# A change to a kernel

A Trainium2 kernel in Tile. Each change is traced through the code before it is run; then its result is given, and at the end why.

## The inputs

From the reference program:

~~~python
D_MODEL = 1024
BATCH = 1
SEQ = 512
DEPTH = 2
CHUNK = 64
HEAD_DIM = 64
NORM_EPS = 1e-6
D_RWKV = D_MODEL // 2
N_RWKV_HEADS = D_RWKV // HEAD_DIM
D_CONV = D_MODEL // 2
CONV_WIDTH = 31
LORA_DECAY = 64
LORA_ICLR = 64
LORA_GATE = 128
GN_EPS = 1e-5 * HEAD_DIM
CONV_LN_EPS = 1e-5
COLS_RWKV = 3 * D_RWKV + LORA_DECAY + LORA_ICLR + LORA_GATE
COLS_A = COLS_RWKV + 2 * D_CONV
N_FOX_HEADS = D_MODEL // HEAD_DIM
D_FOX = N_FOX_HEADS * HEAD_DIM
COLS_C = 4 * D_FOX + N_FOX_HEADS
Q_BLOCK = 128
D_FF = 2816
N_A_LAYERS = (DEPTH + 1) // 2
N_C_LAYERS = DEPTH // 2
GRID_W = 64
ROPE_THETA = 10000.0
EPS = 1e-6
MLA_HEADS = 6
MLA_NOPE = 64
MLA_ROPE = 32
MLA_V = 64
MLA_Q_RANK = 256
MLA_KV_RANK = 128
GQA_HEADS = 6
GQA_KV_HEADS = 2
GQA_DIM = 64
GMLP_GROUPS = 4
GMLP_DIM = 64
GMLP_CHUNK = 128
W_A = MLA_HEADS * MLA_V
W_B = GQA_HEADS * GQA_DIM
W_C = GMLP_GROUPS * GMLP_DIM
D_MIX = W_A + W_B + W_C
D_IN = 1568
MEM_TOKENS = 256
MEM_HEADS = 4
MEM_DIM = 128
CONV_W = 3
def setup_inputs(seed=0):
    out = dict(first_inputs(seed))
    for name, value in second_inputs(seed + 1).items():
        if name != "x":
            out[name + "_2"] = value
    return out
def setup_inputs(seed=0):
    import zlib
    import numpy as np
    out = dict(_drawn_inputs(seed))
    spreads = {}
    factors = {'a_lnx_g': 5.072,
     'c_q_norm_g': 7.198,
     'c_k_norm_g': 7.938,
     'mla_q_norm_2': 8.0,
     'gqa_q_norm_2': 8.0,
     'gqa_k_norm_2': 8.0,
     'gmlp_v_norm_2': 5.163,
     'gmlp_b_s_2': 5.412,
     'mem_x_norm_2': 8.0,
     'mem_kv_norm_2': 8.0,
     'ffn_conv_b_2': 8.0}
    for name, (base, spread) in spreads.items():
        noise = np.random.default_rng([zlib.crc32(name.encode()), seed]).standard_normal(out[name].shape)
        drawn = base * np.exp(spread * noise) if base else spread * noise
        out[name] = __import__('jax').numpy.asarray(drawn.astype(out[name].dtype))
    for name, factor in factors.items():
        out[name] = (out[name] * factor).astype(out[name].dtype)
    return out
~~~

## The kernel

This version passes the check below. Parts that the changes do not touch are left out, as marked.

~~~python
from contextlib import ExitStack, contextmanager
import numpy as np
import concourse.bass as bass
import concourse.tile as tile
from concourse import mybir
F32 = mybir.dt.float32
F32R = mybir.dt.float32r
I32 = mybir.dt.int32
AF = mybir.ActivationFunctionType
ALU = mybir.AluOpType
AX = mybir.AxisListType
PSUM = bass.MemoryType.PSUM
S = 512
D = 1024
KT = D // 128
# ... lines 16 to 18 left out
MT = 256
CH = 64
GK = 6
DECAY_C = float(np.exp(-0.5))
class Weights:
# ... lines 24 to 33 left out
    def add(self, name, w, tiles, kfirst=GK):
        kt = w.shape[0] // 128
# ... lines 36 to 49 left out
    def add_rows(self, name, w):
        kt, n = w.shape[0] // 128, w.shape[1]
        per = max(1, 1024 // n)
        wc = w.reshape(kt, 128, n).transpose(1, 0, 2)
        self.plan[name] = (kt, n, [(k, min(per, kt - k)) + self._put(wc[:, k:k + per]) for k in range(0, kt, per)])
    def flat(self):
        return np.concatenate(self.parts)
# ... lines 57 to 59 left out
        self.at = {}
        self.n = 0
    def add(self, name, a):
        a = np.asarray(a, dtype=np.float32)
        if a.ndim == 1:
            p = min(128, a.size)
            a = a.reshape(-1, p).T
        full = np.zeros((128, a.shape[1]), np.float32)
        full[:a.shape[0]] = a
        self.at[name] = (self.n, a.shape[1], a.shape[0])
        self.cols.append(full)
        self.n += a.shape[1]
    def array(self):
        return np.ascontiguousarray(np.concatenate(self.cols, axis=1))
def _cols(a, b):
    return np.arange(a, b)
def _tiles(a, b, w=128):
    return [np.arange(i, min(i + w, b)) for i in range(a, b, w)]
GQA_ORDER = [0, 3, 1, 4, 2, 5]
def _rope_table(d_rot):
    n = d_rot // 4
    inv = (np.float32(10000.0) ** (-np.arange(n, dtype=np.float32) / np.float32(n))).astype(np.float32)
    t = np.arange(S)
    row = (t // 64).astype(np.float32)
    col = (t % 64).astype(np.float32)
    ang = np.concatenate([row[:, None] * inv, col[:, None] * inv], axis=-1)
    c = np.repeat(np.cos(ang), 2, axis=1).T
    s = np.repeat(np.sin(ang), 2, axis=1).T.copy()
    s[0::2] *= -1.0
    return c.astype(np.float32), s.astype(np.float32)
# ... lines 90 to 105 stand in the diff
        for r in (0, 32, 64, 96):
            sel[r + h, h] = 1.0
    cc.add("sel", sel)
def layout(inp):
    a = {k: np.asarray(v) for k, v in inp.items()}
    W, V, V2, C = Weights(), Columns(), Columns(), Columns()
    ffn_tiles = []
    for i in range(FT):
        ffn_tiles += [_cols(i * 128, (i + 1) * 128), _cols(DFF + i * 128, DFF + (i + 1) * 128)]
    out_tiles = _tiles(0, D)
    def ffn1(l, s):
        gu = np.concatenate([a["ffn_w_gate"][l, s], a["ffn_w_up"][l, s]], axis=1)
        W.add(f"gu{l}{s}", gu, ffn_tiles)
        W.add(f"dn{l}{s}", a["ffn_w_down"][l, s], out_tiles, 0)
    for l in range(DEPTH):
        for i in range(6):
# ... lines 122 to 132 stand in the diff
    for nm in ("a_decay_base", "a_iclr_base", "a_k_k", "a_k_a", "a_lnx_g", "a_lnx_b", "b_conv_b", "b_ln_g", "b_ln_b"):
        V.add(nm, a[nm][0])
    V.add("a_r_k", a["a_r_k"][0].reshape(-1))
    V.add("convw", a["b_conv_w"][0].T.reshape(4, 128, 31).transpose(1, 0, 2).reshape(128, 124))
    V2.add("lora", np.concatenate([a["a_decay_up"][0], a["a_iclr_up"][0]], axis=0))
    V2.add("gate_up", a["a_gate_up"][0])
    ffn1(0, 1)
    ffn1(1, 0)
    W.add("c_f", a["c_w_in"][0], [_cols(4096, 4112)], 0)
# ... lines 142 to 176 left out
        for nm in ("mix_norm_2", "mem_x_norm_2", "mem_kv_norm_2", "ffn_norm_2", "mla_q_norm_2", "mla_kv_norm_2"):
# ... lines 178 to 189 left out
    c64, s64 = _rope_table(64)
    c32, s32 = _rope_table(32)
    T = Columns()
# ... lines 193 to 206 left out
    return arrays, dict(W=W.plan, V=V.at, V2=V2.at, C=C.at, T=T.at, nv=V.n, nc=C.n)
NLE = "natural_log_exp_and_others"
ETH = "exp_and_others"
class Build:
    def __init__(self, ctx, tc, ap, meta, out, upto=None):
        self.tc, self.nc, self.ap, self.m, self.out = tc, tc.nc, ap, meta, out
        self.upto = upto
        pool = lambda n, b, **k: ctx.enter_context(tc.tile_pool(name=n, bufs=b, **k))
        self.constp = pool("const", 1)
        self.xp = pool("xp", 1)
        self.up = pool("up", 16)
# ... lines 218 to 223 stand in the diff
    @contextmanager
    def sbuf(self, name, wb=2):
        with self.tc.tile_pool(name=name, bufs=1, reuse_waits="tile") as p:
            if not self.sbs:
                self.wb = wb
            self.sbs.append(p)
            yield p
            self.sbs.pop()
    @contextmanager
    def psum(self, **tags):
        with self.tc.tile_pool(name="ps", bufs=1, space=PSUM, reuse_waits="tile") as p:
            old = getattr(self, "psp", None), getattr(self, "psb", None)
            self.psp, self.psb = p, tags
            yield
            self.psp, self.psb = old
    def T(self, tag, bufs, dt=F32, shape=(S,), pool=None):
        return (pool or self.sbs[-1]).tile([128, *shape], dt, tag=tag, name=tag, bufs=bufs)
    def U(self, dt=F32R):
        return self.up.tile([128, S], dt, tag="u", name="u")
    def P(self, tag="mm"):
        return self.psp.tile([128, S], F32, tag=tag, name=tag, bufs=self.psb[tag])
    def sm(self):
        return self.smp.tile([128, 16], F32, tag="s", name="s")
    def load_const(self):
# ... lines 248 to 254 stand in the diff
    def cload(self, pool, src, nm):
        o, n, _ = self.m[{"const": "C", "small": "V2", "rope": "T"}[src]][nm]
        t = pool.tile([128, n], F32, name=f"c_{nm}", tag=f"c_{nm}")
        self.nc.gpsimd.dma_start(out=t, in_=self.ap[src][:, o:o + n])
        return t
    def v(self, nm, i=0, p=128, p0=0):
        o = self.m["V"][nm][0] + i
        return self.vec[p0:p0 + p, o:o + 1]
    def tt(self, out, a, b, op):
        self.nc.vector.tensor_tensor(out=out, in0=a, in1=b, op=op)
    def mul(self, out, a, b):
        self.tt(out, a, b, ALU.mult)
    def add(self, out, a, b):
        self.tt(out, a, b, ALU.add)
    def sub(self, out, a, b):
        self.tt(out, a, b, ALU.subtract)
    def pmul(self, out, a, b):
        self.nc.gpsimd.tensor_tensor(out=out, in0=a, in1=b, op=ALU.mult)
    def padd(self, out, a, b):
        self.nc.gpsimd.tensor_tensor(out=out, in0=a, in1=b, op=ALU.add)
    def ts(self, out, a, s1, s2, op0, op1=None):
        kw = {} if op1 is None else {"op1": op1}
        self.nc.vector.tensor_scalar(out=out, in0=a, scalar1=s1, scalar2=s2, op0=op0, **kw)
    def stt(self, out, a, s, b, op0, op1):
        self.nc.vector.scalar_tensor_tensor(out=out, in0=a, scalar=s, in1=b, op0=op0, op1=op1)
    def act(self, out, a, f, scale=1.0, bias=None, accum=None):
# ... lines 281 to 287 left out
        elif f in (AF.Exp, AF.Ln, AF.Tanh):
# ... lines 289 to 293 left out
    def cp(self, out, a, scale=1.0):
        self.act(out, a, AF.Copy, scale=scale)
    def mm(self, ps, l, r, start, stop):
        self.nc.tensor.matmul(ps, l, r, start=start, stop=stop)
# ... lines 298 to 301 left out
    def tr(self, ps, a):
        k = a.shape[0]
        self.nc.tensor.transpose(ps, a, self.ident[:k, :k])
# ... lines 305 to 307 left out
    def split_u(self, src):
        hi, lo = self.U(), self.U()
        self.split(src, hi, lo)
        return hi, lo
# ... lines 312 to 314 left out
        hi, lo = (self.T(t, self.wb, F32R, (1024,), self.sbs[0]) for t in ("wh", "wl"))
# ... lines 316 to 318 left out
    def lin(self, name, u, consume, n=S, korder=None):
        kt, groups = self.m["W"][name]
# ... lines 321 to 345 left out
    def linear(self, *a, **k):
        for _ in self.lin(*a, **k):
            pass
    def linear_rows(self, name, u, blocks, consume):
        kt, n, pcs = self.m["W"][name]
        pss = [self.P() for _ in blocks]
        for k0, nk, off, sz in pcs:
# ... lines 353 to 357 left out
        for b, ps in zip(blocks, pss):
            consume(b, ps)
    def newton(self, v, w):
        nc = self.nc
        y, t = self.sm(), self.sm()
        v, y, t = v[:, :w], y[:, :w], t[:, :w]
        self.ts(y.bitcast(I32), v.bitcast(I32), -0.5, 0x5F1FFFF9, ALU.mult, ALU.add)
        for k, c in ((0.703952253, 2.38924456), (0.5 * (1 + 3.2e-7), 3.0)):
            self.mul(t, y, y)
            self.stt(t, t, -k, v, ALU.mult, ALU.mult)
            self.stt(y, t, k * c, y, ALU.add, ALU.mult)
        return y
    def rsqrt_cols(self, groups, scale, eps, heads=1, n=S, op=ALU.add):
        ps = self.P("z")
# ... lines 372 to 383 left out
    def spread(self, y, heads=1, n=S):
        z = self.P("z")
        m = 128 // heads
        for b in range(n // 128):
            for h in range(heads):
                c = b * heads + h
                self.mm(z[h * m:h * m + m, b * 128:(b + 1) * 128], y[:, c:c + 1].to_broadcast([128, m]), self.ident, True, True)
        return z
    def rstd(self, accs, n_el, eps=1e-6, n=S, out=None):
        y = self.rsqrt_cols([accs], 1.0 / n_el, eps, n=n)[0]
        z = self.spread(y, n=n)
        r = out if out is not None else self.rp.tile([128, S], F32, tag="r", name="r")
        self.cp(r[:, :n], z[:, :n])
        return r, y
    def squares(self, tiles, n=S):
        acc, n_acc = None, 0
# ... lines 400 to 412 left out
        u, acc = [], None
# ... lines 414 to 431 left out
        R, self.rt = self.rstd([acc], D)
        return u, R
    def post_norm(self, name, u, gname, half, falloc, korder=None):
        f, acc = [], []
# ... lines 436 to 449 left out
        self.linear(name, u, consume, korder=korder)
        r, _ = self.rstd(acc, D)
# ... lines 452 to 457 left out
        def consume(m, ps, w):
            self.add(self.x[m], ps, self.x[m])
        self.linear(name, u, consume, korder=korder)
# ... lines 461 to 481 left out
    def ffn2(self, l):
        nc = self.nc
        with self.sbuf("ffn", 3), self.psum(mm=7, z=1):
            u, R = self.pre_norm(f"ffn_norm_2{l}")
            h, st = [], {}
            def consume(m, ps, w):
# ... lines 488 to 496 left out
                if m % 2 == 0:
                    sg = self.T("sg", 2)
# ... lines 499 to 507 left out
    def probs(self, passes, q0, n, causal, pbufs):
# ... lines 509 to 516 left out
        nm = self.sm()
# ... lines 518 to 523 left out
    def attend(self, passes, T, v, consume):
        pn = [self.probs(passes, qb * 128, T, False, 8) for qb in range(4)]
        o = self.P("o")
        nb = T // 128
# ... lines 528 to 535 left out
    def attend2(self, heads, causal, out, scale=1.0):
        nc = self.nc
        for half in range(2):
            qs = (2 * half, 2 * half + 1)
            nk = 2 * half + 2 if causal else 4
            pn = [[self.probs(ps, qb * 128, (qb + 1) * 128 if causal else 512, causal, 6) for qb in qs] for ps, _ in heads]
            o = self.P("o")
            for e in range(2):
                for kp in range(0, nk, 2):
# ... lines 545 to 556 left out
                    self.split(t[:, c0:], hi[:, c0:], lo[:, c0:])
                    for j, kb in enumerate((kp + 1, kp)):
                        for n, x in enumerate((hi, lo)):
                            self.mm(o[:, e * 256:e * 256 + 256], heads[e][1](kb), x[:, j * 256:j * 256 + 256],
                                    kp == 0 and j == 0 and n == 0, kp + 2 == nk and j == 1 and n == 1)
            lo = self.T("ol", 2)
            self.cp(lo[0:64], o[64:128], scale=scale)
            for e in range(2):
                c = slice(e * 256, e * 256 + 256)
# ... lines 566 to 871 stand in the diff
            sq = self.T("sq", 2)
            self.act(sq, q, AF.Square)
            sqs.append([sq])
        for q, g, y in zip(qs, gs, self.rsqrt_cols(sqs, 1.0 / 64, 1e-6, 2)):
            self.stt(q, q, g, self.spread(y, 2), ALU.mult, ALU.mult)
    def mixer_c(self, upd):
        nc, tc = self.nc, self.tc
        with self.sbuf("c") as ph:
            self.causal = self.cload(ph, "const", "causal")
            sel = self.cload(ph, "const", "sel")
# ... lines 882 to 884 left out
            og, vt = [], {}
            with self.psum(mm=6, z=2):
                u, R = self.pre_norm("g12", upd)
# ... lines 888 to 894 left out
                st = {"rt": self.rt}
                self.linear_rows("c_v0", u, range(4), consume_v(0))
                def fgate(m, ps, w):
# ... lines 898 to 911 left out
                    for i in range(4):
                        r0 = 64 * (1 - i % 2)
                        self.cp(K2[i][r0:r0 + 16], t)
                    hi = K2[1][0:16].bitcast(F32)
                    for i in range(4):
                        r0 = 64 * (1 - i % 2) + 32
# ... lines 918 to 920 left out
            with self.psum(s=3, t=2, o=1, mm=1, z=1):
                st = {}
                def consume(m, ps, w):
# ... lines 924 to 975 left out
        r, _ = self.rstd([self.squares(tiles)], n_el)
# ... lines 977 to 1212 left out
        st = {"upd": None, "pre": None}
# ... lines 1214 to 1219 left out
        steps = [
            lambda: ffn(0, 0, "g00", "g01"),
            lambda: mix(self.mixer_ab),
            lambda: ffn(0, 1, "g04", "g05"),
            lambda: ffn(1, 0, "g10", "g11"),
            lambda: mix(self.mixer_c),
# ... lines 1226 to 1237 left out
        lo, hi = self.upto if self.upto else (0, len(steps))
# ... lines 1239 to 1255 left out
~~~

## The check

Each version is built for the chip and then run in the instruction-level simulator with its race detector on. The run must end, and the outputs must be finite and agree with the reference within bounds. A version can fail by a data race, a semaphore race, a deadlock, NaN or inf, wrong values, a read of memory that it has not written, or a refusal by the build. The simulator fills memory that was never written with NaN and refuses most reads of bytes that still belong to an earlier tile. Tile gives a tile its slot at its first write; tiles of one tag take their slots in the order in which the code first writes them, while other ready work may be reordered; a deadlock over slots is found when the kernel is built.

## Change 1, to the kernel above

~~~diff
--- before.py
+++ after.py
@@ -90,16 +90,15 @@
 def _constants(cc):
     j = np.arange(128)[:, None]
     t = np.arange(128)[None, :]
-    same = (j // CH) == (t // CH)
-    su = (same & (j < t)).astype(np.float32)
-    ui = (same & (j <= t)).astype(np.float32)
     cc.add("ident", np.eye(128, dtype=np.float32))
-    cc.add("i2", np.concatenate([np.eye(64, dtype=np.float32)] * 2, axis=0))
-    cc.add("bones", same.astype(np.float32))
-    cc.add("gmask", np.concatenate([su, ui, su, ui], axis=1))
-    for s in (1, 2, 4, 8, 16, 32):
-        m = ((j // (2 * s)) == (t // (2 * s))) & ((j // s) % 2 == 0) & ((t // s) % 2 == 1)
-        cc.add(f"lev{s}", m.astype(np.float32))
+    cc.add("bones", (j // CH == t // CH).astype(np.float32))
+    r, q = np.arange(CH)[:, None], np.arange(CH)[None, :]
+    su, ui, on = (r < q).astype(np.float32), (r <= q).astype(np.float32), np.ones((CH, CH), np.float32)
+    cc.add("gm", np.block([[on, ui, ui, su], [su, ui, ui, on]]))
+    q = np.arange(64)[None, :]
+    r = j % 64
+    cc.add("m16", ((r // 32 == q // 32) & (r // 16 % 2 == 1) & (q // 16 % 2 == 0)).astype(np.float32))
+    cc.add("bm", (r // 16 == q // 16).astype(np.float32))
     cc.add("causal", np.where(j >= t, 0.0, -1e30).astype(np.float32))
     sel = np.zeros((128, 16), np.float32)
     for h in range(16):
@@ -122,11 +121,11 @@
             V.add(f"g{l}{i}", a["norm_gains"][l, i])
     ffn1(0, 0)
     ab = [_cols(1536, 1664), _cols(1664, 1792)]
-    for i in range(4):
-        ab += [_cols(2304 + i * 128, 2432 + i * 128), _cols(1792 + i * 128, 1920 + i * 128)]
+    conv = [(_cols(2304 + i * 128, 2432 + i * 128), _cols(1792 + i * 128, 1920 + i * 128)) for i in range(4)]
+    ab += [*conv[0], *conv[1]]
     for i in range(4):
         ab += [_cols(512 + i * 128, 640 + i * 128), _cols(i * 128, 128 + i * 128)]
-    ab += _tiles(1024, 1536)
+    ab += [*conv[2], *conv[3]] + _tiles(1024, 1536)
     W.add("ab_in", a["a_w_in"][0], ab)
     W.add("ab_out", a["ab_w_out"][0], out_tiles)
     V.add("mu", a["a_shift_mu"][0])
@@ -218,6 +217,7 @@
         self.rp = pool("rp", 2)
         self.wp = pool("wp", 3)
         self.smp = pool("sm", 24)
+        self.drp = pool("dr", 1, space=bass.MemoryType.DRAM)
         self.sbs = []
         self.table = None
         self.load_const()
@@ -248,7 +248,7 @@
         nc, m = self.nc, self.m
         self.vec = self.constp.tile([128, m["nv"]], F32, name="vec")
         nc.gpsimd.dma_start(out=self.vec, in_=self.ap["vec"])
-        self.ident, self.bones, self.i2 = (self.cload(self.constp, "const", n) for n in ("ident", "bones", "i2"))
+        self.ident, self.bones = (self.cload(self.constp, "const", n) for n in ("ident", "bones"))
         self.ones = self.constp.tile([128, 128], F32, name="ones")
         nc.vector.memset(self.ones, 1.0)
         self.one = self.ones[:, 0:1]
@@ -566,306 +566,328 @@
                 self.stt(out[e * 64:e * 64 + 64, half * 256:half * 256 + 256], o[0:64, c], scale, lo[0:64, c], ALU.mult, ALU.add)
     def mixer_ab(self, upd):
         nc, tc = self.nc, self.tc
-        with ExitStack() as es:
-            ph = es.enter_context(self.sbuf("ab", 3))
+        with self.sbuf("ab") as ph:
             big = lambda n, *s: ph.tile([128, *s], F32, name=n)
             glu = [big(f"glu{i}", S + 30) for i in range(4)]
-            NB, KP = big("NB", 4, S), big("KP", 4, S)
-            AR, PC = big("AR", 4, 4, 2, 128), big("PC", 4, 8)
-            bon = [big(f"bon{i}", S) for i in range(4)]
-            vT = [big(f"vT{i}", S) for i in range(4)]
+            AR, NK = big("AR", 4, 4, 4, CH), big("NK", 4, 4, 4, CH)
+            PC, UV = big("PC", 4, 8), big("UV", 8, S)
+            bon = big("bon", 4, S)
             sgate = big("sgate", S)
-            b128 = lambda t: t.rearrange("p (b t) -> p b t", t=128)
+            v4 = lambda t: t.rearrange("p (b c t) -> p b c t", c=2, t=CH)
             c64 = lambda t: t.rearrange("p (c t) -> p c t", t=CH)
-            with self.sbuf("abin") as pin, self.psum(mm=6, z=2):
-                lora = self.cload(pin, "small", "lora")
-                scm = self.T("scm", 1)
+            flat = lambda t: t.rearrange("p b k t -> p (b k t)")
+            st, sg, aa, Pt, kt, cv = {}, [], [], [None] * 4, [None] * 4, {}
+            kinds = [("w", 0), ("g", 0)] + [("c", i) for i in (0, 0, 1, 1)]
+            kinds += [x for i in range(4) for x in (("k", i), ("r", i))] + [("c", i) for i in (2, 2, 3, 3)] + [("v", i) for i in range(4)]
+            mu_at = {"w": 12, "g": 13, "k": 4, "r": 0, "v": 8}
+            def shift(ps, mu):
+                t = self.T("sh", 1, shape=(S + 1,))
+                nc.vector.memset(t[:, 0:1], 0.0)
+                self.mul(t[:, 1:], ps, R)
+                d = self.T("d", 2)
+                self.sub(d, t[:, :S], t[:, 1:])
+                o = self.T("o", 3)
+                self.stt(o, d, self.v("mu", mu), t[:, 1:], ALU.mult, ALU.add)
+                return o
+            def consume(m, ps, w):
+                kind, i = kinds[m]
+                if kind == "c":
+                    t = self.T("d", 2)
+                    if m % 2 == 0:
+                        self.mul(t, ps, R)
+                        st["s"] = self.T("cs", 2)
+                        self.act(st["s"], t, AF.Tanh, scale=0.5)
+                    else:
+                        self.stt(t, ps, 0.5, R, ALU.mult, ALU.mult)
+                        nc.vector.memset(glu[i][:, 0:30], 0.0)
+                        self.stt(glu[i][:, 30:], st["s"], 1.0, t, ALU.add, ALU.mult)
+                        cv[i] = self.conv(glu[i], i)
+                    return
+                o = shift(ps, mu_at[kind] + i)
+                if kind == "w":
+                    th = self.T("cx", 1)
+                    self.act(th[0:64], o[0:64], AF.Tanh)
+                    for i in range(4):
+                        for dst, src, nm in ((sg, th[0:64], "a_decay_base"), (aa, o[64:128], "a_iclr_base")):
+                            z = self.P("z")
+                            r0 = 0 if dst is sg else 64
+                            self.mm(z, lora[r0:r0 + 64, i * 128:(i + 1) * 128], src, True, True)
+                            t = flat(NK[:, i, 0:2] if dst is sg else NK[:, i, 2:4])
+                            self.act(t, z, AF.Sigmoid, bias=self.v(nm, i))
+                            dst.append(t)
+                elif kind == "g":
+                    self.act(sgate, o, AF.Sigmoid)
+                elif kind == "k":
+                    cs, cx = self.T("cs", 2), self.T("cx", 1)
+                    nc.vector.tensor_tensor_scan(cs, scm, sg[i], 0.0, ALU.mult, ALU.add)
+                    self.sub(cx, cs, sg[i])
+                    Pt[i], Pv = self.T("Pt", 2), self.T("Pv", 1)
+                    self.act(Pt[i], cs, AF.Exp, scale=-DECAY_C)
+                    self.act(cx, cx, AF.Exp, scale=-DECAY_C)
+                    self.act(Pv, cs, AF.Exp, scale=DECAY_C)
+                    nc.vector.tensor_copy(PC[:, i, :], c64(Pt[i])[:, :, CH - 1])
+                    kx, sq = self.T("kx", 2), self.T("sq", 2)
+                    self.ts(kx, o, self.v("a_k_k", i), None, ALU.mult)
+                    self.act(sq, kx, AF.Square)
+                    self.mul(kx, kx, self.spread(self.rsqrt_cols([[sq]], 1.0, 1e-24, 2, op=ALU.max)[0], 2))
+                    self.pmul(AR[:, i, :, 0::3], v4(kx), v4(cx))
+                    nb, d = self.T("d", 2), self.T("d", 2)
+                    self.stt(nb, kx, -1.0, aa[i], ALU.mult, ALU.mult)
+                    self.ts(d, aa[i], 1.0, self.v("a_k_a", i), ALU.subtract, ALU.mult)
+                    kt[i] = self.T("k2", 2)
+                    self.stt(kt[i], d, 1.0, o, ALU.add, ALU.mult)
+                    self.mul(NK[:, i, :, 0::3], v4(nb), v4(Pv))
+                    self.pmul(NK[:, i, :, 1:3], v4(kt[i]), v4(Pv))
+                elif kind == "r":
+                    self.pmul(AR[:, i, :, 1:3], v4(o), v4(Pt[i]))
+                    t = self.T("d", 2)
+                    self.stt(t, o, self.v("a_r_k", i), kt[i], ALU.mult, ALU.mult)
+                    z = self.P("z")
+                    self.mm(z, self.bones, t, True, True)
+                    self.cp(bon[:, i], z)
+                else:
+                    self.pmul(bon[:, i], bon[:, i], o)
+                    z = self.P("z")
+                    for b in range(4):
+                        self.tr(z[:, b * 128:(b + 1) * 128], o[:, b * 128:(b + 1) * 128])
+                    for c in range(2):
+                        self.cp(UV.rearrange("p (b c) x -> p b c x", c=2)[64 * (1 - c):64 * (1 - c) + 64, :, c, i * 128:i * 128 + 128],
+                                z.rearrange("p (b x) -> p b x", x=128)[64 * c:64 * c + 64])
+            def more(n, taps=4):
+                for _ in range(n):
+                    next(lin)
+                    steps(taps)
+            def steps(n):
+                for _ in range(n):
+                    for i in sorted(cv):
+                        if next(cv[i], None) is not None:
+                            break
+            with self.psum(mm=6, z=2):
+                lora = self.T("k2", 2)
+                nc.gpsimd.dma_start(out=lora, in_=self.ap["small"][:, self.m["V2"]["lora"][0]:][:, :S])
+                scm = glu[3][:, 0:S]
                 nc.vector.memset(scm, 1.0)
                 nc.vector.memset(c64(scm)[:, :, 0:1], 0.0)
                 u, R = self.pre_norm("g02", upd)
-                st, sg, aa, Pt, kt = {}, [], [], [None] * 4, [None] * 4
-                kinds = [("w", 0), ("g", 0)] + [("c", i) for i in range(8)]
-                kinds += [x for i in range(4) for x in (("k", i), ("r", i))] + [("v", i) for i in range(4)]
-                mu_at = {"w": 12, "g": 13, "k": 4, "r": 0, "v": 8}
-                def shift(ps, mu):
-                    t = self.T("sh", 2, shape=(S + 1,))
-                    nc.vector.memset(t[:, 0:1], 0.0)
-                    self.mul(t[:, 1:], ps, R)
-                    d = self.T("d", 2)
-                    self.sub(d, t[:, :S], t[:, 1:])
-                    o = self.T("o", 4)
-                    self.stt(o, d, self.v("mu", mu), t[:, 1:], ALU.mult, ALU.add)
-                    return o
-                def consume(m, ps, w):
-                    if 2 <= m < 10:
-                        i = (m - 2) // 2
-                        t = self.T("d", 2)
-                        self.mul(t, ps, R)
-                        if m % 2 == 0:
-                            st["s"] = self.T("cs", 2)
-                            self.act(st["s"], t, AF.Sigmoid)
-                        else:
-                            nc.vector.memset(glu[i][:, 0:30], 0.0)
-                            self.mul(glu[i][:, 30:], t, st["s"])
-                        return
-                    kind, i = kinds[m]
-                    o = shift(ps, mu_at[kind] + i)
-                    if kind == "w":
-                        th = self.T("cx", 1)
-                        self.act(th[0:64], o[0:64], AF.Tanh)
-                        for i in range(4):
-                            for dst, src, nm in ((sg, th[0:64], "a_decay_base"), (aa, o[64:128], "a_iclr_base")):
-                                z = self.P("z")
-                                r0 = 0 if dst is sg else 64
-                                self.mm(z, lora[r0:r0 + 64, i * 128:(i + 1) * 128], src, True, True)
-                                t = (NB if dst is sg else KP)[:, i]
-                                self.act(t, z, AF.Sigmoid, bias=self.v(nm, i))
-                                dst.append(t)
-                    elif kind == "g":
-                        self.act(sgate, o, AF.Sigmoid)
-                    elif kind == "k":
-                        cs, cx = self.T("cs", 2), self.T("cx", 1)
-                        nc.vector.tensor_tensor_scan(cs, scm, sg[i], 0.0, ALU.mult, ALU.add)
-                        self.sub(cx, cs, sg[i])
-                        Pt[i], Pv = self.T("Pt", 2), self.T("Pv", 1)
-                        self.act(Pt[i], cs, AF.Exp, scale=-DECAY_C)
-                        self.act(cx, cx, AF.Exp, scale=-DECAY_C)
-                        self.act(Pv, cs, AF.Exp, scale=DECAY_C)
-                        nc.vector.tensor_copy(PC[:, i, :], c64(Pt[i])[:, :, CH - 1])
-                        kx, sq = self.T("kx", 2), self.T("sq", 2)
-                        self.ts(kx, o, self.v("a_k_k", i), None, ALU.mult)
-                        self.act(sq, kx, AF.Square)
-                        self.mul(kx, kx, self.spread(self.rsqrt_cols([[sq]], 1.0, 1e-24, 2, op=ALU.max)[0], 2))
-                        self.pmul(AR[:, i, :, 0, :], b128(kx), b128(cx))
-                        nb_ = self.T("d", 2)
-                        self.mul(nb_, kx, aa[i])
-                        self.stt(NB[:, i], nb_, -1.0, Pv, ALU.mult, ALU.mult)
-                        self.ts(nb_, aa[i], 1.0, self.v("a_k_a", i), ALU.subtract, ALU.mult)
-                        kt[i] = self.T("k2", 2)
-                        self.stt(kt[i], nb_, 1.0, o, ALU.add, ALU.mult)
-                        self.pmul(KP[:, i], kt[i], Pv)
-                    elif kind == "r":
-                        self.pmul(AR[:, i, :, 1, :], b128(o), b128(Pt[i]))
-                        t = self.T("d", 2)
-                        self.stt(t, o, self.v("a_r_k", i), kt[i], ALU.mult, ALU.mult)
-                        z = self.P("z")
-                        self.mm(z, self.bones, t, True, True)
-                        self.cp(bon[i], z)
-                    else:
-                        self.pmul(bon[i], bon[i], o)
-                        z = self.P("z")
-                        for b in range(4):
-                            self.tr(z[:, b * 128:(b + 1) * 128], o[:, b * 128:(b + 1) * 128])
-                        for b in range(4):
-                            self.cp(vT[b][:, i * 128:(i + 1) * 128], z[:, b * 128:(b + 1) * 128])
-                self.linear("ab_in", u, consume)
-                del u
-            with self.sbuf("abscan") as sp:
-                with self.psum(iz=4, g=2, c=2):
-                    self.scan(sp, NB, KP, AR, PC, vT)
-                cv = self.conv(glu)
-            with self.sbuf("abtail") as sp:
-                self.ab_tail(sp, cv, AR, bon, sgate)
-            uab = self.uab
+                lin = self.lin("ab_in", u, consume)
+                more(9, 4)
+            with self.psum(mm=2, z=1, g=2, iz=1, c=2):
+                self.scan(ph, NK, AR, PC, UV, bon, sgate, more, steps)
+                steps(200)
+                ub = self.conv_norm(glu)
+                uab = [self.split_u(bon[:, i]) for i in range(4)] + ub
         return lambda falloc: self.post_norm("ab_out", uab, "g03", False, falloc, korder=[4, 5, 6, 7, 0, 1, 2, 3])
-    def scan(self, sp, NB, KP, AR, PC, vT):
-        nc = self.nc
-        gmask = self.cload(sp, "const", "gmask")
-        lev = {s: self.cload(sp, "const", f"lev{s}") for s in (1, 2, 4, 8, 16, 32)}
-        G = [self.U(F32) for _ in range(2)]
-        St = [self.U(F32) for _ in range(3)]
-        for t in G + St:
-            nc.gpsimd.memset(t, 0.0)
-        ring = lambda n: [self.U(F32) for _ in range(n)]
-        AZ, WZ, TN, TK = ring(1), ring(2), ring(2), ring(2)
-        DD = ring(4)
-        h4 = lambda t: t.rearrange("p (h t) -> p h t", t=128)
-        hc = lambda h: slice(h * 128, (h + 1) * 128)
-        bc = lambda t: t.rearrange("p (o t) -> p o t", o=1).to_broadcast([128, 4, 128])
-        blk = {}
-        def stage_a(b):
-            bs = slice(b * 128, (b + 1) * 128)
-            d = blk[b] = {"X": [], "GA": [], "GE": [], "GD": [], "D": []}
-            tn, tk = TN[b % 2], TK[b % 2]
+    def scan(self, ph, NK, AR, PC, UV, bon, sgate, more, steps):
+        nc, tc = self.nc, self.tc
+        gm, m16, bm = (self.cload(ph, "const", n) for n in ("gm", "m16", "bm"))
+        drp = self.drp
+        hc = lambda h, w=128: slice(h * w, (h + 1) * w)
+        h4 = lambda t, w=128: t.rearrange("p (h t) -> p h t", t=w)
+        G, D, NT, Y = {}, {}, {}, {}
+        d1, d2 = ([drp.tile([1, 128 * 1040] if k == 1 else [128, 256], F32, name=f"dr{k}{i}") for i in range(2)] for k in (1, 2))
+        cc = lambda c: slice(c * CH, c * CH + CH)
+        half0 = ["Pt", "Pt", "Pv", "kx", "kx", "k2", "k2", "cx"]
+        def grams(ci):
+            b, c = ci // 2, ci % 2
+            G[ci] = []
+            for q in range(2):
+                z = self.P("g")
+                for hh in range(4):
+                    i, e = (q * 4 + hh) // 2, hh % 2
+                    l, r = (t[cc(e), i, b, 2 * c:2 * c + 2].rearrange("p k t -> p (k t)") for t in (NK, AR))
+                    self.mm(z[:, hc(hh)], l, r, True, True)
+                tag = half0.pop(0) if ci < 4 else None
+                g = self.T(tag, {"Pv": 1, "cx": 1}.get(tag, 2)) if tag else self.U(F32)
+                self.cp(g, z)
+                o = ((ci % 4) * 8 + q * 4) * 4160
+                nc.sync.dma_start(out=d1[ci // 4][0, o:o + 4 * 4160].rearrange("(h x) -> h x", x=4160)[:, :4096].rearrange("h (r t) -> r h t", t=CH),
+                                  in_=h4(g)[cc(c), :, cc(c)])
+                self.pmul(h4(g), h4(g), gm[:, hc(c)].rearrange("p (o t) -> p o t", o=1).to_broadcast([128, 4, 128]))
+                G[ci].append(g)
+        def tokens(ci):
+            b, c = ci // 2, ci % 2
+            t = self.T("cs", 2)
+            self.pmul(h4(t), NK[:, :, b, 2 * c:2 * c + 2].rearrange("p i k t -> p i (k t)"), PC[:, :, ci:ci + 1].to_broadcast([128, 4, 128]))
             z = self.P("g")
             for i in range(4):
-                self.tr(z[:, hc(i)], AR[:, i, b, 0, :])
-            for q in range(2):
-                X = self.T("X", 4)
-                self.cp(h4(X)[:, :, 0:64], z[:, q * 256:q * 256 + 256].rearrange("p (h c) -> p h c", c=64))
-                d["X"].append(X)
-            pcb = PC[:, :, 2 * b:2 * b + 2].rearrange("p i (c o) -> p i c o", o=1).to_broadcast([128, 4, 2, CH])
-            for src, dst in ((NB, tn), (KP, tk)):
-                t = self.T("nk", 1)
-                self.mul(t.rearrange("p (i c t) -> p i c t", c=2, t=CH), src[:, :, bs].rearrange("p i (c t) -> p i c t", t=CH), pcb)
-                z = self.P("g")
-                for i in range(4):
-                    self.tr(z[:, hc(i)], t[:, hc(i)])
-                self.cp(dst, z)
-            gm = gmask.rearrange("p (f t) -> p f t", t=128)
-            ge2, gd2 = (self.T(t, self.wb, F32, (1024,), self.sbs[0]) for t in ("wh", "wl"))
-            for q in range(2):
-                ga, gb = self.T("GA", 4), self.T("GB", 1)
-                ge, gd = (t[:, q * 512:q * 512 + 512] for t in (ge2, gd2))
-                for hh in range(4):
-                    h = q * 4 + hh
-                    i, r0 = h // 2, 64 * (h % 2)
-                    rs = slice(r0, r0 + 64)
-                    rhs = AR[rs, i, b].rearrange("p e t -> p (e t)")
-                    z = self.P("g")
-                    self.mm(z[:, 0:256], NB[rs, i, bs], rhs, True, True)
-                    self.mm(z[:, 256:512], KP[rs, i, bs], rhs, True, True)
-                    for j, g in enumerate((ga, ge, gb, gd)):
-                        self.mul(g[:, hc(hh)], z[:, hc(j)], gm[:, j])
-                z = self.P("g")
-                for hh in range(4):
-                    i = (q * 4 + hh) // 2
-                    self.mm(z[:, hc(hh)], gb[:, hc(hh)], vT[b][:, hc(i)], True, True)
-                zz = z.rearrange("p (i e c) -> p i e c", e=2, c=128)
-                X4 = d["X"][q].rearrange("p (i e c) -> p i e c", e=2, c=128)
+                self.tr(z[:, hc(i)], t[:, hc(i)])
+            NT[ci] = nts[ci % 4]
+            self.cp(NT[ci], z)
+        def solve(hf):
+            (M, X), t = (self.T(n, 1, shape=(16, 16)) for n in ("M", "X")), self.T("sq", 2)
+            nc.sync.dma_start(out=M, in_=d1[hf][0].rearrange("(p x) -> p x", x=1040)[:, :1024].rearrange("p (s t) -> p s t", t=CH)[:, :, :16])
+            nc.vector.memset(X, 0.0)
+            nc.vector.memset(X.rearrange("p s t -> p (s t)")[:, 0:256:17], 1.0)
+            nc.vector.tensor_copy(X[:, 1:, 0:1], M[:, 0, 1:].rearrange("p (t o) -> p t o", o=1))
+            for s in range(1, 15):
+                n = 15 - s
+                w = t[:, :n * (s + 1)].rearrange("p (t j) -> p t j", j=s + 1)
+                self.mul(w, M[:, s, s + 1:].rearrange("p (t o) -> p t o", o=1).to_broadcast([128, n, s + 1]),
+                         X[:, s, 0:s + 1].rearrange("p (o j) -> p o j", o=1).to_broadcast([128, n, s + 1]))
+                self.add(X[:, s + 1:, 0:s + 1], w, X[:, s + 1:, 0:s + 1])
+            nc.sync.dma_start(out=d2[hf], in_=X.rearrange("p s t -> p (s t)"))
+        def inverse(b):
+            x = self.T("x16", 2, shape=(8, 16))
+            for c in range(2):
+                r = (2 * b + c) % 4 * 32
+                nc.sync.dma_start(out=x[cc(c)], in_=d2[b // 2][r:r + 32].rearrange("p x -> (p x)").rearrange("(h r t) -> r h t", h=8, t=16))
+            T = self.T("Ts", 2)
+            self.mul(T.rearrange("p (h k t) -> p h k t", k=4, t=16), x.rearrange("p h (o t) -> p h o t", o=1).to_broadcast([128, 8, 4, 16]),
+                     bm.rearrange("p (o k t) -> p o k t", o=1, t=16).to_broadcast([128, 8, 4, 16]))
+            D[b] = self.T("Ds", 2) if b < 2 else self.T("Pt", 2)
+            d, T8, d8 = D[b], h4(T, CH), h4(D[b], CH)
+            nc.vector.transpose(d, T)
+            ga = lambda c, h, s: G[2 * b + c][h // 4][:, h % 4 * 128 + c * CH:][:, s]
+            z = self.P("iz")
+            for c in range(2):
+                for h in range(8):
+                    self.mm(z[cc(c), hc(h, CH)], ga(c, h, slice(0, CH))[cc(c)], T8[cc(c), h], True, True)
+            W = self.T("Ws", 1)
+            self.mul(h4(W, CH), h4(z, CH), m16.rearrange("p (o t) -> p o t", o=1).to_broadcast([128, 8, CH]))
+            z = self.P("iz")
+            for c in range(2):
+                for h in range(8):
+                    self.mm(z[cc(c), hc(h, CH)], d8[cc(c), h], W[cc(c), hc(h, CH)], True, True)
+            self.add(T, T, z)
+            nc.vector.transpose(d, T)
+            lo, hi = ([slice(c * CH + k * 32, c * CH + k * 32 + 32) for c in range(2)] for k in range(2))
+            z = self.P("iz")
+            for c in range(2):
+                for h in range(8):
+                    self.mm(z[hi[c], hc(h, 32)], ga(c, h, slice(32, 64))[lo[c]], T8[lo[c], h, 0:32], True, True)
+            W = self.T("Ws", 1)
+            for c in range(2):
+                self.cp(W[hi[c], 0:256], z[hi[c], 0:256])
+            z = self.P("iz")
+            for c in range(2):
+                for h in range(8):
+                    self.mm(z[lo[c], hc(h, 32)], W[hi[c], hc(h, 32)], d8[hi[c], h, 32:64], True, True)
+            for c in range(2):
+                self.cp(d8[lo[c], :, 32:64], h4(z[:, 0:256], 32)[lo[c]])
+        def chunk(ci):
+            b, c = ci // 2, ci % 2
+            me, ot = cc(c), cc(1 - c)
+            S0, S1 = st[ci % 2], st[(ci + 1) % 2]
+            g = lambda h: G[ci][h // 4][:, hc(h % 4)]
+            z = self.P("c")
+            for i in range(4):
+                if ci:
+                    self.mm(z[:, hc(i)], AR[:, i, b, 2 * c:2 * c + 2].rearrange("p k t -> p (k t)"), S0[:, hc(i)], True, False)
                 for e in range(2):
-                    nc.vector.tensor_copy(X4[:, :, e, 64:128], zz[:, :, e, e * 64:e * 64 + 64])
-                d["GA"].append(ga)
-                d["GE"].append(ge)
-                d["GD"].append(gd)
-        def stage_b(b):
-            d = blk[b]
-            for q in range(2):
-                Dn = DD[(2 * b + q) % 4]
-                am = self.T("Am", 3)
-                self.pmul(h4(am), h4(d["GA"][q]), bc(lev[1]))
-                self.add(h4(Dn), h4(am), bc(self.ident))
-                d["D"].append(Dn)
-            for s in (2, 4, 8, 16, 32):
-                F, Am, Z = [None] * 2, [None] * 2, [None] * 2
-                for q in range(2):
-                    z = self.P("iz")
-                    for hh in range(4):
-                        self.tr(z[:, hc(hh)], d["D"][q][:, hc(hh)])
-                    F[q] = self.T("F", 2)
-                    self.cp(F[q], z)
-                    Am[q] = self.T("Am", 3)
-                    self.pmul(h4(Am[q]), h4(d["GA"][q]), bc(lev[s]))
-                for q in range(2):
-                    z = self.P("iz")
-                    for hh in range(4):
-                        self.mm(z[:, hc(hh)], Am[q][:, hc(hh)], F[q][:, hc(hh)], True, True)
-                    Z[q] = self.T("Z", 2)
-                    self.cp(Z[q], z)
-                for q in range(2):
-                    z = self.P("iz")
-                    for hh in range(4):
-                        self.mm(z[:, hc(hh)], Z[q][:, hc(hh)], d["D"][q][:, hc(hh)], True, True)
-                    self.add(d["D"][q], d["D"][q], z)
-        def stage_c(b):
-            d = blk[b]
-            az, wz, tn, tk, vt = AZ[0], WZ[b % 2], TN[b % 2], TK[b % 2], vT[b]
-            for q in range(2):
-                z = self.P("c")
-                for hh in range(4):
-                    self.mm(z[:, hc(hh)], d["D"][q][:, hc(hh)], d["X"][q][:, hc(hh)], True, True)
-                zz = h4(z)
-                hs = slice(q * 256, q * 256 + 256)
-                self.cp(az[:, hs].rearrange("p (h c) -> p h c", c=64), zz[:, :, 0:64])
-                self.cp(wz[:, hs].rearrange("p (h c) -> p h c", c=64), zz[:, :, 64:128])
-            rt = self.T("rt", 1)
+                    h = 2 * i + e
+                    self.mm(z[me, hc(h, CH)], g(h)[ot, cc(c)], UV[ot, ci, hc(h, CH)], ci == 0, True)
+            H = HY[ci % 2]
+            if ci:
+                self.cp(H, z)
+            else:
+                self.cp(H[me], z[me])
             z = self.P("c")
             for h in range(8):
-                i, e = h // 2, h % 2
-                self.mm(z[e * 64:e * 64 + 64, hc(i)], az[:, h * 64:h * 64 + 64], d["GE"][h // 4][:, hc(h % 4)], True, True)
-            self.add(h4(rt), h4(z), AR[:, :, b, 1, :])
-            zy = self.P("c")
+                self.mm(z[me, hc(h, CH)], h4(D[b], CH)[me, h], H[me, hc(h, CH)], True, True)
+            nc.vector.tensor_copy(UV[me, ci], z[me])
+            if ci < 7:
+                z = self.P("c")
+                for i in range(4):
+                    self.mm(z[:, hc(i)], NT[ci][:, hc(i)], UV[:, ci, hc(i)], True, True)
+                if ci:
+                    ps = self.T("cs", 2)
+                    self.pmul(h4(ps), h4(S0), PC[:, :, ci:ci + 1].to_broadcast([128, 4, 128]))
+                for e in range(2):
+                    o, a = (h4(t)[cc(e), :, cc(e)] for t in (S1, z))
+                    if ci:
+                        self.add(o, a, h4(ps)[cc(e), :, cc(e)])
+                    else:
+                        nc.vector.tensor_copy(o, a)
+            z = self.P("c")
+            for h in range(8):
+                self.mm(z[me, hc(h, CH)], g(h)[:, cc(1 - c)], UV[:, ci, hc(h, CH)], True, True)
+            if c == 0:
+                Y[b] = self.T("o", 3)
+            if ci:
+                self.add(Y[b][me], z[me], H[ot])
+            else:
+                self.cp(Y[b][me], z[me])
+        def normed(b):
+            y, bc = Y[b], lambda t: t.rearrange("p (h o) -> p h o", o=1).to_broadcast([128, 8, CH])
+            m, v = self.sm(), self.sm()
+            nc.vector.tensor_reduce(out=m[:, 0:8], in_=h4(y, CH), op=ALU.add, axis=AX.X)
+            self.ts(m[:, 0:8], m[:, 0:8], -1.0 / CH, None, ALU.mult)
+            self.add(h4(y, CH), h4(y, CH), bc(m[:, 0:8]))
+            sq = self.T("sq", 2)
+            self.act(sq, y, AF.Square)
+            nc.vector.tensor_reduce(out=v[:, 0:8], in_=h4(sq, CH), op=ALU.add, axis=AX.X)
+            self.ts(v[:, 0:8], v[:, 0:8], 1.0 / CH, 64e-5, ALU.mult, ALU.add)
+            self.mul(h4(y, CH), h4(y, CH), bc(self.newton(v, 8)))
+            z = self.P("z")
             for i in range(4):
-                for e in range(2):
-                    h = 2 * i + e
-                    o = zy[e * 64:e * 64 + 64, hc(i)]
-                    self.mm(o, wz[:, h * 64:h * 64 + 64], d["GE"][h // 4][:, hc(h % 4)], True, False)
-                    self.mm(o, vt[:, h * 64:h * 64 + 64], d["GD"][h // 4][:, hc(h % 4)], False, True)
-            yl = AR[:, :, b, 0, :]
-            self.cp(yl, h4(zy))
-            for c in range(2):
-                ci = b * 2 + c
-                ts = slice(c * 64, c * 64 + 64)
-                S0, S1, Gc = St[ci % 3], St[(ci + 1) % 3], G[c]
-                if 0 < ci < 7:
-                    z = self.P("c")
-                    for i in range(4):
-                        self.mm(z[:, hc(i)], az[ts, hc(i)], tn[ts, hc(i)], True, True)
-                    dp = self.T("dp", 1, shape=(256,)).rearrange("p (i j) -> p i j", j=64)
-                    self.pmul(dp, self.i2.rearrange("p (o j) -> p o j", o=1).to_broadcast([128, 4, 64]),
-                              PC[:, :, ci].rearrange("p (i o) -> p i o", o=1).to_broadcast([128, 4, 64]))
-                    for e in range(2):
-                        rs = slice(e * 64, e * 64 + 64)
-                        self.add(h4(Gc)[rs, :, rs], h4(z)[rs, :, rs], dp[rs])
-                if ci < 7:
-                    z = self.P("c")
-                    for i in range(4):
-                        self.mm(z[:, hc(i)], tk[ts, hc(i)], vt[ts, hc(i)], True, False)
-                        self.mm(z[:, hc(i)], tn[ts, hc(i)], wz[ts, hc(i)], False, ci == 0)
-                        if ci > 0:
-                            self.mm(z[:, hc(i)], Gc[:, hc(i)], S0[:, hc(i)], False, True)
-                    nc.vector.tensor_copy(h4(S1)[0:64, :, 0:64], h4(z)[0:64, :, 0:64])
-                    self.cp(h4(S1)[64:128, :, 64:128], h4(z)[64:128, :, 64:128])
-                if ci > 0:
-                    z = self.P("c")
-                    for i in range(4):
-                        self.mm(z[:, i * 64:i * 64 + 64], S0[:, hc(i)], h4(rt)[:, i, ts], True, True)
-                    self.add(yl[:, :, ts], z[:, 0:256].rearrange("p (i t) -> p i t", t=64), yl[:, :, ts])
-        stage_a(0)
-        stage_b(0)
-        for b in range(4):
-            if b < 3:
-                stage_a(b + 1)
-                stage_b(b + 1)
-            stage_c(b)
-    def conv(self, glu):
-        cv = []
+                self.tr(z[:, hc(i)], y[:, hc(i)])
+            t = self.T("d", 2)
+            self.mul(h4(t), h4(z), gg[:, :, hc(b)])
+            self.add(bon[:, :, hc(b)], bon[:, :, hc(b)], h4(t))
+        for ci in range(4):
+            grams(ci)
+            more(1)
+        solve(0)
+        more(4)
+        inverse(0)
+        inverse(1)
+        st, nts, HY = ([self.U(F32) for _ in range(n)] for n in (2, 4, 2))
+        for t in st:
+            nc.gpsimd.memset(t, 0.0)
+        for ci in range(4):
+            tokens(ci)
+        for ci in range(4):
+            if ci < 2:
+                grams(2 * ci + 4)
+                grams(2 * ci + 5)
+            chunk(ci)
+            tokens(ci + 4)
+            if ci == 1:
+                solve(1)
+            steps(6)
+        inverse(2)
+        inverse(3)
+        gup, gg = self.T("cs", 2), NK.rearrange("p i b k t -> p i (b k t)")[:, :, 0:S]
+        nc.gpsimd.dma_start(out=gup, in_=self.ap["small"][:, self.m["V2"]["gate_up"][0]:][:, :S])
         for i in range(4):
-            a = self.T("cv", 2)
-            self.ts(a, glu[i][:, 0:S], self.v("convw", i * 31), self.v("b_conv_b", i), ALU.mult, ALU.add)
-            for j in range(1, 31):
-                dst = a if j < 30 else glu[i][:, 30:]
-                self.stt(dst, glu[i][:, j:j + S], self.v("convw", i * 31 + j), a, ALU.mult, ALU.add)
-            cv.append(glu[i][:, 30:])
-        return cv
-    def ab_tail(self, sp, cv, AR, bon, sgate):
-        with self.psum(z=8):
-            gup = self.cload(sp, "small", "gate_up")
-            acc = self.T("cva", 1)
-            self.add(acc, cv[0], cv[1])
-            self.add(acc, acc, cv[2])
-            self.add(acc, acc, cv[3])
             z = self.P("z")
-            self.mm(z, self.ones, acc, True, True)
-            mean = self.T("cva", 1)
-            self.cp(mean, z, scale=1.0 / 512)
-            for i in range(4):
-                self.sub(cv[i], cv[i], mean)
-            r, _ = self.rstd([self.squares(cv)], 512, 1e-5)
-            yc = []
-            for i in range(4):
-                y = AR[:, i, :, 0, :]
-                y3 = lambda t: t.rearrange("p (b t) -> p b t", t=128)
-                z = self.P("z")
-                for b in range(4):
-                    self.mm(z[:, b * 128:(b + 1) * 128], self.bones, y[:, b], True, True)
-                t = self.T("yc", 4)
-                self.stt(y3(t), y3(z), -1.0 / 64, y, ALU.mult, ALU.add)
-                sq = self.T("sq", 2)
-                self.act(sq, t, AF.Square)
-                rs = self.spread(self.rsqrt_cols([[sq]], 1.0 / 64, 64e-5, 2)[0], 2)
-                self.stt(t, t, self.v("a_lnx_g", i), rs, ALU.mult, ALU.mult)
-                self.stt(t, t, self.v("a_lnx_b", i), bon[i], ALU.add, ALU.add)
-                z = self.P("z")
-                self.mm(z, gup[:, i * 128:(i + 1) * 128], sgate, True, True)
-                self.mul(t, t, z)
-                yc.append(t)
-            ub = []
-            for i in range(4):
-                self.mul(cv[i], cv[i], r)
-                self.act(cv[i], cv[i], AF.Silu, scale=self.v("b_ln_g", i), bias=self.v("b_ln_b", i))
-                ub.append(self.split_u(cv[i]))
-            self.uab = [self.split_u(t) for t in yc] + ub
+            self.mm(z, gup[:, hc(i)], sgate, True, True)
+            self.cp(gg[:, i], z, scale=self.v("a_lnx_g", i))
+            self.stt(bon[:, i], bon[:, i], self.v("a_lnx_b", i), z, ALU.add, ALU.mult)
+        for ci in range(4, 8):
+            chunk(ci)
+            if ci == 5:
+                normed(0)
+            if ci > 4:
+                normed(ci - 4 if ci < 7 else 3)
+            steps(6)
+    def conv(self, x, i):
+        a = self.T("cv", 1)
+        w = lambda j: self.v("convw", i * 31 + j)
+        self.ts(a, x[:, 0:S], w(0), self.v("b_conv_b", i), ALU.mult, ALU.add)
+        yield 1
+        for j in range(1, 31):
+            self.stt(a if j < 30 else x[:, 30:], x[:, j:j + S], w(j), a, ALU.mult, ALU.add)
+            yield 1
+    def conv_norm(self, glu):
+        cv = [g[:, 30:] for g in glu]
+        acc = self.T("cv", 1)
+        self.add(acc, cv[0], cv[1])
+        self.add(acc, acc, cv[2])
+        self.add(acc, acc, cv[3])
+        z = self.P("z")
+        self.mm(z, self.ones, acc, True, True)
+        mean = self.T("cv", 1)
+        self.cp(mean, z, scale=1.0 / 512)
+        for i in range(4):
+            self.sub(cv[i], cv[i], mean)
+        r, _ = self.rstd([self.squares(cv)], 512, 1e-5)
+        ub = []
+        for i in range(4):
+            self.mul(cv[i], cv[i], r)
+            self.act(cv[i], cv[i], AF.Silu, scale=self.v("b_ln_g", i), bias=self.v("b_ln_b", i))
+            ub.append(self.split_u(cv[i]))
+        return ub
     def head_norm(self, qs, gs):
         sqs = []
         for q in qs:
~~~

### Trace

1. Hunks in order.
- `_constants`: `i2`, `gmask` and `lev*` go. `gm` [128,256], `m16` [128,64] and `bm` [128,64] come.
- `layout`: the `ab_in` tile order becomes w, g, conv0, conv1, four (k,r) pairs, conv2, conv3, four v, which is 22 tiles.
- `__init__`: DRAM pool `drp`. `load_const`: `i2` dropped.
- `mixer_ab`: one SBUF pool `ab` with `wb` 2. New tiles `AR`, `NK` [4,4,4,64], `UV` [8,512] and `bon` [4,512]. `lora` moves to tag `k2`, `scm` aliases `glu[3]`. The generator `lin` is driven by `more`, and a second PSUM pool has `mm=2, z=1, g=2, iz=1, c=2`.
- `scan`: rewritten as `grams`, `tokens`, `solve`, `inverse`, `chunk` and `normed`, with DRAM tiles `d1` and `d2`.
- `conv` becomes a generator. `conv_norm` replaces `ab_tail`.

2. Does `kinds` match the weight order? It has 2+4+8+4+4 = 22 entries in the same order. Conv tiles sit at m = 2..5 and 14..17, and the even m holds columns 2304 onward, the gate. The odd branch gives (tanh(g/2)+1)·0.5·ps·R = sigmoid(g)·a, which is correct.

3. Count of `next(lin)`: 9 + 4×1 + 4 = 17 calls for 22 tiles. The yield lines of `lin` are left out, so the number of tiles per call cannot be fixed, and this count decides nothing here. The second PSUM pool takes 2+1+2+1+2 = 8 banks, and it opens after the first pool has closed.

4. Does `scm = glu[3][:, 0:S]` survive? The last `tensor_tensor_scan` reading it is at m = 12. `glu[3]` is overwritten at m = 17. Both use one tile, so Tile orders the write after the read. `sg[i]` and `aa[i]` occupy `NK[:, i, 0:2]` and `NK[:, i, 2:4]`. They are last read by `self.sub(cx, cs, sg[i])` and `self.ts(d, aa[i], ...)`, before the writes to `NK[:, i, :, 0::3]` and `1:3`. `lora` in `k2` is finished at m = 0, so `kt[1]` can take its slot.

5. Layout of `grams`. Per block b, `AR` holds [a c0, r c0, r c1, a c1] and `NK` holds [nb c0, k c0, k c1, nb c1]. For c = 0 the slice 0:2 gives (nb,k)×(a,r), and `gm[:, 0:128]` = [[on, ui],[su, ui]]. For c = 1 the slice 2:4 gives (k,nb)×(r,a), and the mask is [[ui, su],[ui, on]]. The unmasked block is nb×a at `[cc(c), :, cc(c)]`, which is the block the DMA sends.

6. Banks in `grams`. `z = self.P("g")` is [128,512] fp32, one bank. For hh = 0..3, `e = hh % 2` gives operands on partitions 0:64, 64:128, 0:64, 64:128, each with K = 64. The output `z[:, hc(hh)]` covers all 128 partitions, because `l` has 128 columns. So hh = 0 writes columns 0:128 from row tile 0, and hh = 1 writes columns 128:256 from row tile 64. Both land in the same bank and in all four quadrants. The removed code took a fresh `z = self.P("g")` inside the `hh` loop, so each row tile had its own PSUM tile.

Is anything between the two matmuls? No instruction stands there, and they write disjoint columns, so no data dependency joins them. Two TensorE writes into one PSUM tile get queue order only under Tile. The Trainium skill, "PSUM — Partial Sum Buffer", states that different row tiles cannot access one bank at the same time, and that two TensorE writes from different row tiles of one tiling mode into one bank × quadrant raise the collision error. The Trainium skill, "TensorE: Matmul & The Clock Gate", states that matmuls in distinct row groups run concurrently. Program order therefore does not separate these writes. This bank conflict appears in `grams(0)`, the first call of `scan`, and recurs 16 times.

7. Other row-tile sites. In `inverse` the first two groups write `z[cc(c), ...]` from operands on `cc(c)`, so rows 0:64 go to quadrants 0–1 and rows 64:128 to quadrants 2–3. The row tiles differ but the quadrants are disjoint. In `chunk` with ci > 0, a K = 128 matmul opens `z[:, hc(i)]`, and K = 64 matmuls from `ot` add into it. All K = 64 matmuls there share one row tile. As far as the bank's bits go, accumulation holds, since each `start=True` matmul is followed by its two adds before the next i clears them.

8. DRAM staging. `d1` holds 128×1040 = 133120 elements, and the 32 slots of the writes, 4160 apart, span 32 × 4160 = 133120. The read for partition p = 4·slot + k starts at slot·4160 + k·1040 = slot·4160 + 16k·64 + 16k, the diagonal block k. For k = 3 the last element read is 3120 + 15·64 + 15 = 4095, inside the 4096 written. For k = 0..2 the rows read stay within written bytes. `d2` rows r:r+32 hold 8 heads × 4 blocks × 256, which matches `(h r t)` with r = 64.

9. Slots of `u` (16). The tiles are `st` 2, `nts` 4, `HY` 2 and `G[4..7]` 8, which makes 16. `G[4]` to `G[7]` are first written after the last `more`. Whether the `pre_norm` tiles are free by then depends on the left-out `lin`. `tokens(ci + 4)` overwrites `nts[ci % 4]` after `chunk(ci)` has read it. `D[2]` and `D[3]` take the `Pt` slots that `G[0]` frees after `chunk(0)`.

10. First reads in `chunk`. At ci = 0 only `z[me]` is written, and only `H[me]` is copied. `S1` is zeroed by the memset and gains its diagonal blocks. `UV[ot, ci]` comes from the v branch and `UV[me, ci]` from `tensor_copy`. `self.add(Y[b][me], z[me], H[ot])` has one PSUM and one SBUF input, which is legal for VectorE.

11. Calls to `normed`. At ci = 4 there is no call. At ci = 5 the calls are `normed(0)` and then `normed(5 - 4)` = 1. At ci = 6 the call is `normed(2)`, and at ci = 7 it is `normed(3)`. All four blocks are covered. `Y[2]` is complete after `chunk(5)`. Tag `o` has 3 slots, and `Y[3]` is first written in `chunk(6)`, after `normed(0)` has released `Y[0]`. `gg` overwrites `NK[:, :, 0:S]` after the last `grams` and `tokens` read it.

12. Weighing. The slot counts, DRAM indices and masks close on the printed lines. The SBUF total in one pool cannot be formed, because tags in left-out lines belong to it. The fault that the printed lines show is in step 6. Adjacent matmuls from row tiles 0 and 64 write one PSUM bank over the same quadrants, with queue order only, in every `grams` call. It does not depend on the schedule. Lower-ranked risks are a refusal for space or a slot deadlock at build time, both resting on unseen lines. The forecast is a data race in the form of a PSUM bank conflict in `grams(0)`.

Verdict before the run: it fails with a data race (chance of passing: 22 in 100).

### Result

The version failed with a data race.

~~~text
PsumBankConflict: PSUM bank conflict (core 0): PE WRITE(g_3506) and the earlier PE WRITE(g_3506) both use PSUM bank 0, partitions 0-31, and nothing orders them: the earlier instruction is PE instruction #2009 and engine PE is only synchronized with PE instructions through #2007. PSUM collision: two Tensor Engine matmuls from different row tiles (stationary operands at SBUF partitions 0 and 64, tiling mode 64x128) write the same PSUM bank quadrant (partitions 0-127 and 0-127) without ordering. The PE array runs different row tiles of one tiling mode concurrently; on trn2 this is NRT error 1004 (PSUM_COLLISION) at 4 or more fp32 columns per matmul and silently wrong sums at 1-2 columns.
Prior Instruction I-3507 :  PE Matmult out=[dt.float32@g_3506_set:[[512, 128], [1, 128]]] in=[dt.float32@AR_2557_set:[[4096, 64], [1, 128]], dt.float32@NK_2558_set:[[4096, 64], [1, 128]]] start_tensor_calc=True stop_tensor_calc=True tile_size=(64, 128) tile_position=(0, 0) 
Current Instruction I-3508 :  PE Matmult out=[dt.float32@g_3506_set+128:[[512, 128], [1, 128]]] in=[dt.float32@AR_2557_set+262144:[[4096, 64], [1, 128]], dt.float32@NK_2558_set+262144:[[4096, 64], [1, 128]]] start_tensor_calc=True stop_tensor_calc=True tile_size=(64, 128) tile_position=(64, 0) 
~~~

## Why change 1 failed

Another version passed the same check. Against the failing version (the hunks that bear on the fault; one other is left out):

~~~diff
--- before.py
+++ after.py
@@ -690,16 +690,15 @@
         def grams(ci):
             b, c = ci // 2, ci % 2
             G[ci] = []
-            for q in range(2):
+            for e in range(2):
                 z = self.P("g")
-                for hh in range(4):
-                    i, e = (q * 4 + hh) // 2, hh % 2
+                for i in range(4):
                     l, r = (t[cc(e), i, b, 2 * c:2 * c + 2].rearrange("p k t -> p (k t)") for t in (NK, AR))
-                    self.mm(z[:, hc(hh)], l, r, True, True)
+                    self.mm(z[:, hc(i)], l, r, True, True)
                 tag = half0.pop(0) if ci < 4 else None
                 g = self.T(tag, {"Pv": 1, "cx": 1}.get(tag, 2)) if tag else self.U(F32)
                 self.cp(g, z)
-                o = ((ci % 4) * 8 + q * 4) * 4160
+                o = ((ci % 4) * 8 + e * 4) * 4160
                 nc.sync.dma_start(out=d1[ci // 4][0, o:o + 4 * 4160].rearrange("(h x) -> h x", x=4160)[:, :4096].rearrange("h (r t) -> r h t", t=CH),
                                   in_=h4(g)[cc(c), :, cc(c)])
                 self.pmul(h4(g), h4(g), gm[:, hc(c)].rearrange("p (o t) -> p o t", o=1).to_broadcast([128, 4, 128]))
@@ -768,14 +767,19 @@
             b, c = ci // 2, ci % 2
             me, ot = cc(c), cc(1 - c)
             S0, S1 = st[ci % 2], st[(ci + 1) % 2]
-            g = lambda h: G[ci][h // 4][:, hc(h % 4)]
+            g = lambda h: G[ci][h % 2][:, hc(h // 2)]
             z = self.P("c")
             for i in range(4):
-                if ci:
-                    self.mm(z[:, hc(i)], AR[:, i, b, 2 * c:2 * c + 2].rearrange("p k t -> p (k t)"), S0[:, hc(i)], True, False)
+                l = AR[:, i, b, 2 * c:2 * c + 2].rearrange("p k t -> p (k t)")
+                s = S0[:, hc(i)]
+                if ci and i < 3:
+                    self.mm(z[:, hc(i)], l, s, i == 0, False)
+                elif ci:
+                    self.mm(z[me, hc(i)], l[:, me], s, False, False)
+                    self.mm(z[ot, hc(i)], l[:, ot], s, False, True)
                 for e in range(2):
                     h = 2 * i + e
-                    self.mm(z[me, hc(h, CH)], g(h)[ot, cc(c)], UV[ot, ci, hc(h, CH)], ci == 0, True)
+                    self.mm(z[me, hc(h, CH)], g(h)[ot, cc(c)], UV[ot, ci, hc(h, CH)], ci == 0, ci == 0 or h == 7)
             H = HY[ci % 2]
             if ci:
                 self.cp(H, z)
@@ -783,7 +787,7 @@
                 self.cp(H[me], z[me])
             z = self.P("c")
             for h in range(8):
-                self.mm(z[me, hc(h, CH)], h4(D[b], CH)[me, h], H[me, hc(h, CH)], True, True)
+                self.mm(z[me, hc(h, CH)], h4(D[b], CH)[me, h % 2 * 4 + h // 2], H[me, hc(h, CH)], True, True)
             nc.vector.tensor_copy(UV[me, ci], z[me])
             if ci < 7:
                 z = self.P("c")
~~~

In `grams`, `z = self.P("g")` is one [128, 512] fp32 bank, and `e = hh % 2` alternates the operand partitions `cc(e)` between 0:64 and 64:128. `self.mm(z[:, hc(hh)], l, r, True, True)` has 128 stationary columns, so each matmul writes partitions 0-127. For hh = 0 it writes columns 0:128 from row tile 0 (I-3507, `tile_position=(0, 0)`). For hh = 1 it writes columns 128:256 from row tile 64 (I-3508, `g_3506_set+128`, `tile_position=(64, 0)`). The columns are disjoint, and only queue order joins them.

The rule comes from the message and from the Trainium skill, "PSUM — Partial Sum Buffer", which agree: different row tiles of one tiling mode may not access one bank × quadrant unsynchronised. The earlier kernel was protected by a fresh `self.P("g")` inside the `hh` loop.

The repair loops `for e in range(2)` outside, with one `z` per `e`, so all four matmuls into a tile share one row tile. This cures the fault. The new order is followed by `o = ((ci % 4) * 8 + e * 4) * 4160`, `G[ci][h % 2][:, hc(h // 2)]` and `h % 2 * 4 + h // 2`.

A chip would be harmed too: at 128 columns, the page and the message give error 1004 (not run on a chip).

The trace in hindsight. Step 6 decided it, naming the pair that the message reports. One count there is loose: "recurs 16 times". Eight `grams` calls × 2 give 16 `g` tiles, each with 3 adjacent switches of row tile, 48 pairs. Steps 3, 9 and 12 rested on left-out lines (`lin`, the SBUF tags). The version was built and reached the simulator, which settles the doubts about space and a build-time slot deadlock. The failing run stopped in `grams`, so it does not test step 7's closure of the accumulation in `chunk`; that code as failed is not run. The trace named no second fault.

To carry over. When a change packs several K = 64 matmuls into one PSUM tile, list each matmul's operand start partition and output quadrants; if the start alternates between 0 and 64 over the same quadrants, give each row tile its own PSUM tile.
